# A change to a kernel

A Trainium2 kernel in Tile. Each change is traced through the code before it is run; then its result is given, and at the end why.

## The inputs

From the reference program:

~~~python
D_MODEL = 1024
BATCH = 1
SEQ = 2048
DEPTH = 1
DEC_BATCH = 8
DEC_SEQ = 16
PAST_LEN = 512
CHUNK = 64
Q_BLOCK = 128
DA_HEADS = 4
DA_HEAD_DIM = 64
DA_WIDTH = DA_HEADS * 2 * DA_HEAD_DIM
DN_HEADS = 4
DN_HEAD_DIM = 128
DN_WIDTH = DN_HEADS * DN_HEAD_DIM
CONV_WIDTH = 4
REL_BUCKETS = 32
REL_MAX_DIST = 128
IN_WIDTH = 4 * DA_WIDTH + 4 * DN_WIDTH + 2 * DN_HEADS + 2 * D_MODEL
DEEPNORM_ALPHA = (2.0 * DEPTH) ** 0.25
DEEPNORM_BETA = (8.0 * DEPTH) ** -0.25
LN_EPS = 1e-5
NORM_EPS = 1e-6
kernel_name = "diffattn_gdn_gated_merge_streaming_step"
F32 = jnp.float32
_first_inputs = setup_inputs
_narrow_inputs = setup_inputs
~~~

The reference program's inputs, by name, type and shape:

~~~text
x_prompt: float32 [1, 2048, 1024]
x_sample: float32 [8, 16, 1024]
c_prompt: float32 [1, 1024]
c_sample: float32 [8, 1024]
cache_k: float32 [1, 8, 512, 4, 128]
cache_v: float32 [1, 8, 512, 4, 128]
state_conv: float32 [1, 8, 3, 1536]
state_delta: float32 [1, 8, 4, 128, 128]
w_ada: float32 [1, 1024, 3072]
b_ada: float32 [1, 3072]
w_in: float32 [1, 1024, 6152]
lam_q1: float32 [1, 64]
lam_k1: float32 [1, 64]
lam_q2: float32 [1, 64]
lam_k2: float32 [1, 64]
subln_w: float32 [1, 128]
conv_w: float32 [1, 4, 1536]
a_log: float32 [1, 4]
dt_bias: float32 [1, 4]
dn_norm_w: float32 [1, 128]
w_pa: float32 [1, 512, 1024]
w_pb: float32 [1, 512, 1024]
w_out: float32 [1, 1024, 1024]
ln_g: float32 [1, 1024]
ln_b: float32 [1, 1024]
rel_table: float32 [32, 4]
~~~

## The kernel

This version passes the check below. Parts that the changes do not touch are left out, as marked.

~~~python
import heapq
import math
from contextlib import ExitStack
import numpy as np
import concourse.bass as bass
import concourse.tile as tile
from concourse import mybir
from concourse._compat import with_exitstack
F32 = mybir.dt.float32
F32R = mybir.dt.float32r
BF16 = mybir.dt.bfloat16
I32 = mybir.dt.int32
AF = mybir.ActivationFunctionType
ALU = mybir.AluOpType
AX = mybir.AxisListType.X
PSUM = bass.MemoryType.PSUM
DRAM = bass.MemoryType.DRAM
P = 128
D = 1024
KD = D // P
SEQ = 2048
BLK = 512
NBLK = SEQ // BLK
NB = 8
DT = 16
PAST = 512
H = 4
NTOK = SEQ + NB * DT
ALPHA = 2.0 ** 0.25
LAM_INIT = 0.2
LN_EPS = 1e-5
NORM_EPS = 1e-6
BIG = 1.0e30
REL0 = 255
C_QA, C_KA, C_VA, C_GA = 0, 512, 1024, 1536
C_QB, C_KB, C_VB, C_Z, C_AB, C_MA, C_MB = 2048, 2560, 3072, 3584, 4096, 4104, 5128
BUFS = dict(g=10, e=10, wt=2, ao=2, u=6, vT=2, z=1, gg=1, a=5, vv=4, k4=6, kq=2, xc=2, h=16, w=6)
def _bucket(rel):
    n = abs(rel)
    b = n if n < 8 else 8 + sum(n >= t for t in (12, 16, 23, 32, 46, 64, 91))
    return b + (16 if rel > 0 else 0)
# ... lines 42 to 44 left out
    same = (j // DT) == (i // DT)
# ... lines 46 to 80 left out
_COFF, _CARR = _constants()
GD = (2, 2)
AD = [(0, 3), (1, 1), (1, 3), (2, 3)]
RD = 4.2
RB = 0.0
NG = 8.0
WL = 0.7
HH = 0.7
WS = 1
WN = 0
MG = 13.0
GO = 1
LS = 2.0
AHEAD = 100000
_NKEEP = _COFF["neg"][0]
@with_exitstack
def layer_kernel(
    ctx: ExitStack, tc: tile.TileContext,
    x_prompt, x_sample, c_prompt, c_sample, cache_k, cache_v, state_conv, state_delta,
    w_ada, b_ada, w_in, lam_q1, lam_k1, lam_q2, lam_k2, subln_w, conv_w, a_log, dt_bias,
    dn_norm_w, w_pa, w_pb, w_out, ln_g, ln_b, rel_table, const_in,
    y_prompt, y_sample, nk_p, nv_p, ncv_p, ndl_p, nk_s, nv_s, ncv_s, ndl_s,
):
    nc = tc.nc
    x_rows = x_prompt.rearrange("b s d -> (b s) d")
    xs_rows = x_sample.rearrange("b s d -> (b s) d")
    y_rows = y_prompt.rearrange("b s d -> (b s) d")
    ys_rows = y_sample.rearrange("b s d -> (b s) d")
    W = w_in[0]
    dram = ctx.enter_context(tc.tile_pool(name="dram", bufs=1, space=DRAM))
    cp = ctx.enter_context(tc.tile_pool(name="cp", bufs=1))
    sm = ctx.enter_context(tc.tile_pool(name="sm", bufs=2))
    wk = ctx.enter_context(tc.tile_pool(name="wk", bufs=1))
    ps = ctx.enter_context(tc.tile_pool(name="ps", bufs=2, space=PSUM))
    V, S, G = nc.vector, nc.scalar, nc.gpsimd
    class Tensor:
        def __init__(self):
            self.us = 0.0
        def matmul(self, out, lhsT, rhs, **kw):
            n = math.prod(rhs.shape[1:])
            rows = 1 if rhs.dtype == BF16 or (rhs.dtype == F32R and n >= 256) else 4
            share = 4 if out.shape[0] <= 32 else 2 if out.shape[0] <= 64 else 1
            self.us += max(rows * n / 2400.0, 0.1) / share
            return nc.tensor.matmul(out, lhsT=lhsT, rhs=rhs, **kw)
        def transpose(self, out, in_, identity):
            self.us += 0.11
            return nc.tensor.transpose(out, in_, identity)
    T = Tensor()
    def ps_pp():
        return ps.tile([P, 512], F32, tag="pp", name="pp_t", bufs=2)
    def ps_t():
        return ps.tile([P, 512], F32, tag="t", name="t_t", bufs=3)
    def ps_v():
        return ps.tile([P, 512], F32, tag="v", name="v_t", bufs=1)
    def ps_g():
        return ps.tile([P, 512], F32, tag="g", name="g_t", bufs=2)
    def tl(tag, name, shape=(P, 512), dt=F32):
        return wk.tile(list(shape), dt, tag=tag, name=name, bufs=BUFS[tag])
    def t4(tag, name, nt=4):
        return tl(tag, name, (P, 4, P))[:, :nt]
    def k4(name):
        return tl("k4", name, (P, 2, 512), F32R)
    def small(n, tag, dt=F32, bufs=None):
        return sm.tile([P, n], dt, tag=tag, name=tag, **({"bufs": bufs} if bufs else {}))
    def bc(ap, n):
        return ap.unsqueeze(2).to_broadcast([ap.shape[0], ap.shape[1], n])
    def rsqrt(x, n, tag):
        yi = small(n, tag + "_i", I32)
        y = small(n, tag + "_y")
        t = small(n, tag + "_t")
        V.tensor_scalar(yi, x.bitcast(I32), 1, -1, ALU.logical_shift_right, ALU.bitwise_xor)
        V.tensor_scalar(y.bitcast(I32), yi, 1597463008, None, ALU.add)
        for _ in range(3):
            V.scalar_tensor_tensor(t, in0=y, scalar=-0.5, in1=y, op0=ALU.mult, op1=ALU.mult)
            V.tensor_tensor(t, in0=t, in1=x, op=ALU.mult)
            V.scalar_tensor_tensor(y, in0=t, scalar=1.5, in1=y, op0=ALU.add, op1=ALU.mult)
        return y
    cst = cp.tile([P, _NKEEP], F32, name="cst")
# ... lines 159 to 162 left out
    ones = cp.tile([P, 1], F32, name="ones")
    V.memset(ones, 1.0)
    def C(n, rows=P):
        o, w = _COFF[n]
        return cst[:rows, o:o + w]
    def Cd(n, rows=P):
        o, w = _COFF[n]
        return const_in[:rows, o:o + w]
    ident = C("ident")
    def ln_mean(x0, x1, mv, n):
        s6 = small(12, "ln_s")
        V.bn_stats(s6[:, 0:6], x0)
        V.bn_stats(s6[:, 6:12], x1)
        V.bn_aggr(mv[:, n, :], s6.rearrange("p (u s) -> p u s", s=6))
    def ln_stats(x0, x1, mv, r, n):
        ln_mean(x0, x1, mv, n)
        ve = small(1, "ln_v")
        V.tensor_scalar(ve, mv[:, n, 1:2], LN_EPS, None, ALU.add)
        V.tensor_copy(r[:, n:n + 1], rsqrt(ve, 1, "ln_r"))
    def ln_apply(x, mv, r, n):
        V.tensor_scalar(x, x, mv[:, n, 0:1], r[:, n:n + 1], ALU.subtract, ALU.mult)
    def rows_of(b, n):
        return xs_rows if n == 4 else x_rows[b * BLK + n * P:b * BLK + (n + 1) * P, :]
    stats = {}
    def new_stats(b):
        stats[b] = (small(10, "mv", bufs=2).rearrange("p (n s) -> p n s", s=2), small(5, "rs", bufs=2))
        return stats[b]
    cT = cp.tile([P, KD, 9], F32, name="cT")
    modT = cp.tile([P, 16, 9], F32, name="modT")
    cth = tl("kq", "cth", (P, D))[:9]
    S.activation(cth, call, AF.Tanh, scale=0.5)
    V.scalar_tensor_tensor(cth, in0=cth, scalar=1.0, in1=call, op0=ALU.add, op1=ALU.mult)
    pt = ps_t()
    for k in range(KD):
        T.transpose(pt[:, 16 * k:16 * k + 9], cth[:, k * P:(k + 1) * P], ident[:9, :9])
    S.activation(cT, pt[:, :128].rearrange("p (k r) -> p k r", r=16)[:, :, 0:9], AF.Copy, scale=0.5)
    def wide_c():
        cw_ = tl("wt", "cw_", (P, KD, 32))
        V.memset(cw_, 0.0)
        V.tensor_copy(cw_[:, :, 0:9], cT)
        return cw_
    def ada(cw_, n, tags):
        pa = ps_g()
        for k in range(KD):
            wa = tl(tags[k % len(tags)], "wa")
            nc.sync.dma_start(wa, w_ada[0][k * P:(k + 1) * P, n * 512:(n + 1) * 512])
            g_ = slice(32 * (k % 4), 32 * (k % 4) + 32)
            T.matmul(pa[g_, :], lhsT=cw_[:, k, :], rhs=wa, start=(k < 4), stop=(k >= 4))
        row = tl("u", "row")
        V.tensor_copy(row, pa)
        return row
    xt0 = []
    mv0, r0 = new_stats(0)
    for n in range(5):
        xt0.append([tl("e", "x0"), tl("e", "x1")])
    def first_rows():
        for n in range(5):
            for u in range(2):
                nc.sync.dma_start(xt0[n][u], rows_of(0, n)[:, u * 512:(u + 1) * 512])
    def first_norm():
        for n in range(5):
            ln_mean(xt0[n][0], xt0[n][1], mv0, n)
        ve = small(5, "ln_v5", bufs=1)
        V.tensor_scalar(ve, mv0[:, :, 1], LN_EPS, None, ALU.add)
        V.tensor_copy(r0, rsqrt(ve, 5, "ln_r5"))
    def first_apply(u):
        for n in range(5):
            ln_apply(xt0[n][u], mv0, r0, n)
    cw_ = wide_c()
    def modulation(n):
        ba = tl(("vT", "z", "gg", "ao")[n], "ba")[0:1]
        nc.sync.dma_start(ba, b_ada[0:1, n * 512:(n + 1) * 512])
        row = ada(cw_, n, "gga")
        pt = ps_v()
        for u in range(4):
            us = slice(u * P, (u + 1) * P)
            T.matmul(pt[:, 16 * u:16 * u + 9], lhsT=row[:, us], rhs=C("sel9"), start=True, stop=False)
            T.matmul(pt[:, 16 * u:16 * u + 9], lhsT=ba[:, us], rhs=ones[0:1].to_broadcast([1, 9]), start=False, stop=True)
        V.tensor_scalar(modT[:, 4 * n:4 * n + 4], pt[:, :64].rearrange("p (u r) -> p u r", r=16)[:, :, 0:9],
                        1.0 if n >= 2 else 0.0, None, ALU.add)
    negb = cp.tile([P, P], BF16, name="negb")
    cw = cp.tile([P, 4, 12], F32, name="cw")
    nexa = cp.tile([P, H], F32, name="nexa")
    dtb = cp.tile([P, H], F32, name="dtb")
    wab1 = cp.tile([P, KD, 16], F32R, name="wab1")
    wab2 = cp.tile([P, KD, 16], F32R, name="wab2")
# ... lines 249 to 261 left out
        pt = ps_g()
# ... lines 263 to 267 left out
    lam = cp.tile([P, 1], F32, name="lam")
    lamc = cp.tile([P, 2], F32, name="lamc")
    lamd = cp.tile([P, 1], F32, name="lamd")
    subw = cp.tile([P, 1], F32, name="subw")
    dnw = cp.tile([P, 1], F32, name="dnw")
    bias = cp.tile([P, H, 256], F32, name="bias")
    biasd = cp.tile([P, 144], F32, name="biasd")
    bv = []
    def setup_attn():
# ... lines 277 to 280 left out
        V.tensor_tensor(lamp, in0=lamv[:, 0::2, :], in1=lamv[:, 1::2, :], op=ALU.mult)
# ... lines 282 to 284 left out
        V.tensor_tensor(lam, in0=lams[:, 0:1], in1=lams[:, 1:2], op=ALU.subtract)
# ... lines 286 to 288 left out
        V.tensor_tensor(lamd, in0=C("cc")[:, 1:2], in1=lamc[:, 1:2], op=ALU.mult)
        V.tensor_tensor(lamd, in0=lamd, in1=C("cc")[:, 0:1], op=ALU.add)
# ... lines 291 to 298 left out
        for h in range(H):
            if h % 2 == 0:
                bv.append(tl("kq", "bv", (P, 2, 512)))
            pb = (ps_g, ps_pp)[h % 2]()
            T.matmul(pb[:, :384], lhsT=rtab[:, h:h + 1].to_broadcast([32, P]), rhs=oh, start=True, stop=True)
            V.tensor_copy(bv[h // 2][:, h % 2, :384], pb[:, :384])
    def place_bias():
        bscr = dram.tile([H, P, 384], F32, name="bscr")
        for h in range(H):
            nc.sync.dma_start(bscr[h], bv[h // 2][:, h % 2, :384])
        for h in range(H):
            src = bscr[h]
            nc.sync.dma_start(bias[:, h, :], bass.AP(tensor=src.tensor, offset=src.offset + 127, ap=[[383, P], [1, 256]]))
            for c in range(2):
                r0_ = 32 * h + 16 * c
                nc.sync.dma_start(biasd[r0_:r0_ + 16, :],
                                  bass.AP(tensor=src.tensor, offset=src.offset + 127, ap=[[383, 16], [1, 144]]))
        V.memset(bias[0:64, :, 192:256], -BIG)
    tscr = dram.tile([2, P, KD, NTOK], F32, name="tscr")
    ascr = dram.tile([2, P, H, NTOK], F32, name="ascr")
    gscr = dram.tile([9, D], F32, name="gscr")
    dec = {n: dram.tile([P, H, P], F32, name="dec_" + n) for n in ("q", "k", "g", "z", "xk", "xq", "xv", "v", "o")}
    lscr = [dram.tile([4, P, 16], F32, name=f"lscr{n}") for n in range(2)]
    dscr = [dram.tile([4, P, 16], F32, name=f"dscr{n}") for n in range(2)]
    gcs = [dram.tile([20, P], F32, name=f"gcs{b}") for b in range(NBLK)]
    kscr, vscr = {}, {}
    cnt = [0]
    halo = cp.tile([P, 12, 3], F32, name="halo")
    V.memset(halo, 0.0)
    state = cp.tile([P, H, P], F32, name="state")
    V.memset(state, 0.0)
    hts = {}
    def halves(x_, hi, lo, eng=G):
        V.tensor_copy(hi, x_)
        eng.tensor_tensor(lo, in0=x_, in1=hi, op=ALU.subtract)
    def next_rows(b, u):
        xs = [tl("au"[u], "xr") for _ in range(4)]
        for n in range(4):
            nc.sync.dma_start(xs[n], rows_of(b, n)[:, u * 512:(u + 1) * 512])
        for n in range(4):
            ln_apply(xs[n], *stats[b], n)
        return xs
    def half_h(b, u, hhi, hlo, xs):
        for k in range(4 * u, 4 * u + 4):
            pt = (ps_t, ps_pp)[k % 2]() if b == 0 else ps_pp()
            for n in range(4):
                T.transpose(pt[:, n * P:(n + 1) * P], xs[n][:, (k % 4) * P:(k % 4 + 1) * P], ident)
            h32 = tl("u", "h32")
            if k % 2 and b:
                V.tensor_scalar(h32, pt, modT[:, 8 + k, 0:1], modT[:, k, 0:1], ALU.mult, ALU.add)
            else:
                S.activation(h32, pt, AF.Identity, bias=modT[:, k, 0:1], scale=modT[:, 8 + k, 0:1])
            halves(h32, hhi[k][:, :512], hlo[k][:, :512], V if b == 0 and k % 2 else G)
            yield HH
        if b == 0:
            pt = ps_t()
            for n in range(4):
                T.transpose(pt[:, n * P:(n + 1) * P], xt0[4][u][:, n * P:(n + 1) * P], ident)
            h32 = tl("u", "h32")
            hd = h32.rearrange("p (n b t) -> p n b t", n=4, t=DT)
            m4 = lambda o: modT[:, o + 4 * u:o + 4 * u + 4, 1:9].unsqueeze(3).to_broadcast([P, 4, NB, DT])
            V.tensor_tensor(hd, in0=pt.rearrange("p (n b t) -> p n b t", n=4, t=DT), in1=m4(8), op=ALU.mult)
            V.tensor_tensor(hd, in0=hd, in1=m4(0), op=ALU.add)
            for n in range(4):
                halves(h32[:, n * P:(n + 1) * P], hhi[4 * u + n][:, 512:], hlo[4 * u + n][:, 512:])
    def new_h():
        return tuple([tl("h", "h" + w, (P, 640), F32R) for _ in range(KD)] for w in ("hi", "lo"))
    def make_h(b, x0):
        hts[b] = new_h()
        x1 = next_rows(b, 1)
        yield from half_h(b, 0, *hts[b], x0)
        yield from half_h(b, 1, *hts[b], x1)
        sig(("h", b), 2)
        yield 2
    def block_stats(b):
        mv, r = new_stats(b)
        for n in range(4):
            xs = [tl("u", "xs") for _ in range(2)]
            for u in range(2):
                nc.sync.dma_start(xs[u], rows_of(b, n)[:, u * 512:(u + 1) * 512])
            ln_stats(xs[0], xs[1], mv, r, n)
            yield
    steps = [(b, h) for b in range(NBLK) for h in range(H)]
    order = []
    m_alpha, m_beta = {}, {}
    for b in range(NBLK):
        rest = [(w, m) for m in range(KD) for w in range(2)]
        na, nbt = ((2, 2, 2, 2), (2, 2, 2, 2)) if b < NBLK - 1 else ((2, 2, 2, 2), (1, 2, 2, 3))
        for h in range(H):
            m_alpha[b, h] = [rest.pop(0) for _ in range(na[h])]
            m_beta[b, h] = [rest.pop(0) for _ in range(nbt[h])]
    bcol = lambda h: [c + h * P for c in (C_KB, C_QB, C_VB)]
    acol = lambda h: [c + h * P for c in (C_KA, C_QA, C_VA)]
    gcol = lambda h: [c + h * P for c in (C_GA, C_Z)]
    mcol = lambda ms: [(C_MA, C_MB)[w] + m * P for w, m in ms]
    order += bcol(0)
    for si, (b, h) in enumerate(steps):
        order += acol(h) + mcol(m_alpha[b, h] + m_beta[b, h][:GO]) + gcol(h) + mcol(m_beta[b, h][GO:])
        if si + 1 < len(steps):
            order += bcol(steps[si + 1][1])
    raws, pairs, kept = {}, {}, {}
    def new_pair():
        return tl("w", "whi", (P, KD, P), F32R), tl("w", "wlo", (P, KD, P), F32R)
    def split_w(raw, pair, key):
        k = 0
        for r in raw:
            whi, wlo = (w_[:, k:k + r.shape[1]] for w_ in pair)
            S.activation(whi, r, AF.Copy)
            V.tensor_tensor(wlo, in0=r, in1=whi, op=ALU.subtract)
            k += r.shape[1]
        kept[key] = [dram.tile([P, KD, P], F32R, name=f"wscr_{key}_{n}") for n in range(2)]
        for d, w_ in zip(kept[key], pair):
            nc.sync.dma_start(d.bitcast(F32), w_.bitcast(F32))
    def load_w(pair, key):
        for d, w_ in zip(kept[key], pair):
            nc.sync.dma_start(w_.bitcast(F32), d.bitcast(F32))
    def fetch(n):
        if n < len(order) and n not in raws and n not in pairs:
            if order[n] in kept:
                pairs[n] = new_pair()
                load_w(pairs[n], order[n])
            else:
                raws[n] = tl("w", "wraw", (P, KD, P))
                nc.sync.dma_start(raws[n], W[:, order[n]:order[n] + P].rearrange("(k p) c -> p k c", p=P))
    def split_n(n):
        if n < len(order):
            fetch(n)
            if n not in pairs:
                pairs[n] = new_pair()
                split_w([raws[n]], pairs[n], order[n])
            fetch(n + 1)
            fetch(n + 2)
    two = [("m", m) for m in range(KD)] + [("o", u, kk) for u in range(2) for kk in range(4)]
    def split_two(n):
        for key in two[:n]:
            raw = [tl("u", "wraw2", (P, 4, P)) for _ in range(2)]
            for w in range(2):
                if key[0] == "m":
                    src = (w_pa, w_pb)[w][0][:, key[1] * P:(key[1] + 1) * P].rearrange("(k p) c -> p k c", p=P)
                else:
                    _, u, kk = key
                    src = w_out[0][(2 * kk + w) * P:(2 * kk + w + 1) * P, u * 512:(u + 1) * 512].rearrange("p (k c) -> p k c", c=P)
                nc.sync.dma_start(raw[w], src)
            split_w(raw, new_pair(), "_".join(map(str, key)))
        del two[:n]
    cur = [0]
    later = []
    def proj(b, evac):
        n0 = cur[0]
        cur[0] += 1
        split_n(n0)
        whi, wlo = pairs.pop(n0)
        hhi, hlo = hts[b]
        for si, (t0, n) in enumerate([(0, 320), (320, 320)] if b == 0 else [(0, 512)]):
            pa = ps_pp()
            q = 0
            for w_, x_ in ((whi, hhi), (whi, hlo), (wlo, hhi)):
                for k in range(KD):
                    T.matmul(pa[:, :n], lhsT=w_[:, k, :], rhs=x_[k][:, t0:t0 + n], start=(q == 0), stop=(q == 23))
                    q += 1
                    if q % 4 == 0 and q < 24:
                        yield
                    if q == 4 and si == 0:
                        split_n(n0 + 1)
                    if q == 8:
                        while later:
                            later.pop(0)()
            if n == 512:
                evac([(pa[:, :512], "m", slice(0, 512))])
            elif t0 == 0:
                evac([(pa[:, :320], "m", slice(0, 320))])
            else:
                evac([(pa[:, :192], "m", slice(320, 512)), (pa[:, 192:320], "d", slice(0, P))])
            yield
    def to_dec(name, h, src, scale=1.0):
        dd = tl("u", "dd")[:, :P]
        S.activation(dd, src, AF.Copy, scale=scale)
        nc.sync.dma_start(dec[name][:, h, :], dd)
    gts = {}
    def make_gates(b):
        hhi, hlo = hts[b]
        nt = 5 if b == 0 else 4
        ab = [tl("u", "abm")] + ([tl("u", "abd")] if b == 0 else [])
        for t0, n in ([(0, 320), (320, 320)] if b == 0 else [(0, 512)]):
            pa = ps_pp()
            for k in range(KD):
                T.matmul(pa[:16, :n], lhsT=wab1[:, k, :], rhs=hhi[k][:, t0:t0 + n], start=(k == 0), stop=False)
            for k in range(KD):
                T.matmul(pa[:16, :n], lhsT=wab2[:, k, :], rhs=hlo[k][:, t0:t0 + n], start=False, stop=(k == KD - 1))
            m = min(n, 512 - t0)
            V.tensor_copy(ab[0][:16, t0:t0 + m], pa[:16, :m])
            if m < n:
                V.tensor_copy(ab[1][:16, :P], pa[:16, m:n])
            yield 0.7
        pg = ps_pp()
        for t in range(nt):
            T.matmul(pg[:, t * 8:t * 8 + 8], lhsT=ab[t // 4][:16, (t % 4) * P:(t % 4 + 1) * P], rhs=C("sel", 16), start=True, stop=True)
        ps3 = pg[:, :nt * 8].rearrange("p (t c) -> p t c", c=8)
        gg = lambda tag, bufs=None: small(20, tag, bufs=bufs).rearrange("p (t h) -> p t h", h=H)[:, :nt]
        xa = gg("xa", 1)
        V.tensor_tensor(xa, in0=ps3[:, :, 0:4], in1=dtb.unsqueeze(1).to_broadcast([P, nt, H]), op=ALU.add)
        beta = gg("beta", 2)
        S.activation(beta, ps3[:, :, 4:8], AF.Tanh, scale=0.5)
        V.tensor_scalar(beta, beta, 0.5, 0.5, ALU.mult, ALU.add)
        ea = gg("ea", 1)
        S.activation(ea, xa, AF.Abs)
        S.activation(ea, ea, AF.Exp, scale=-1.0)
        u = gg("ua", 1)
        V.tensor_scalar(u, ea, 1.0, None, ALU.add)
# ... lines 508 to 510 left out
        V.tensor_scalar(d, u, -1.0, None, ALU.add)
        V.tensor_tensor(d, in0=ea, in1=d, op=ALU.subtract)
        V.reciprocal(u, u)
        V.tensor_tensor(d, in0=d, in1=u, op=ALU.mult)
        V.tensor_tensor(l1, in0=l1, in1=d, op=ALU.add)
        V.tensor_scalar(xa, xa, 0.0, None, ALU.max)
        V.tensor_tensor(l1, in0=l1, in1=xa, op=ALU.add)
        g = gg("g", 2)
        V.tensor_tensor(g, in0=l1, in1=nexa.unsqueeze(1).to_broadcast([P, nt, H]), op=ALU.mult)
        yield 5
        pc = ps_pp()
        T.matmul(pc[:, 0:16], lhsT=C("U"), rhs=g[:, 0:4, :], start=True, stop=True)
        T.matmul(pc[:, 32:48], lhsT=ones.to_broadcast([P, P]), rhs=g[:, 0:4, :], start=True, stop=True)
# ... lines 524 to 553 left out
    bout, aout, gout = {}, {}, {}
    def conv_silu(taps, x_, y, th, dst):
        V.tensor_scalar(y, x_(3), taps(3), None, ALU.mult)
        for j in range(3):
            V.scalar_tensor_tensor(y, in0=x_(j), scalar=taps(j), in1=y, op0=ALU.mult, op1=ALU.add)
        S.activation(th, y, AF.Tanh)
        V.scalar_tensor_tensor(dst, in0=th, scalar=1.0, in1=y, op0=ALU.add, op1=ALU.mult)
    def b_proj(b, h):
        si = steps.index((b, h))
        kq = tl("kq", "kq", (P, 2, 512))
        for dst, ci, nm in ((kq[:, 0], 4 + h, "xk"), (kq[:, 1], h, "xq"), (None, 8 + h, "xv")):
            if dst is None:
                if si >= BUFS["vT"]:
                    yield ("prep", *steps[si - BUFS["vT"]])
                dst = vT = tl("vT", "vT")
            xc = tl("xc", "xc", (P, 3 + BLK))
            V.tensor_copy(xc[:, 0:3], halo[:, ci, :])
            def ev(parts, xc=xc, nm=nm):
                for p_, k, sl in parts:
                    if k == "m":
                        S.activation(xc[:, 3 + sl.start:3 + sl.stop], p_, AF.Copy)
                    else:
                        to_dec(nm, h, p_)
            yield from proj(b, ev)
            V.tensor_copy(halo[:, ci, :], xc[:, BLK:BLK + 3])
            conv_silu(lambda j: cw[:, j, ci:ci + 1], lambda j: xc[:, j:j + BLK], tl("u", "y"), tl("u", "th"), dst)
        bout[b, h] = dict(kq=kq, vT=vT)
        sig(("b", b, h), 5)
    def gate_proj(b, h):
        res = []
        si = steps.index((b, h))
        for tag, nm, ev_ in (("gg", "g", "attn"), ("z", "z", "gdn")):
            if si >= BUFS[tag]:
                yield (ev_, *steps[si - BUFS[tag]])
            g2 = tl(tag, nm + "2")
            def ev(parts, g2=g2, nm=nm):
                for p_, k, sl in parts:
                    n = sl.stop - sl.start
                    th = tl("u", "th")[:, :n]
                    S.activation(th, p_, AF.Tanh, scale=0.5)
                    if k == "m":
                        V.scalar_tensor_tensor(g2[:, sl], in0=th, scalar=1.0, in1=p_, op0=ALU.add, op1=ALU.mult)
                    else:
                        V.scalar_tensor_tensor(th, in0=th, scalar=1.0, in1=p_, op0=ALU.add, op1=ALU.mult)
                        nc.sync.dma_start(dec[nm][:, h, :], th)
            yield from proj(b, ev)
            res.append(g2)
        gout[b, h] = res
        sig(("gate", b, h), 2)
    def gdn_prep(src, sl, rows_, negm, alloc, res):
# ... lines 604 to 608 left out
        pt = ps_g()
# ... lines 610 to 617 left out
        V.tensor_tensor(dcy, in0=dcy, in1=negm.unsqueeze(1).to_broadcast([P, nt, P]), op=ALU.add)
# ... lines 619 to 625 left out
        V.tensor_tensor(brk, in0=rk, in1=sl("beta"), op=ALU.mult)
        brk2 = small(4, "brk2")[:, :nt]
        V.tensor_tensor(brk2, in0=brk, in1=rk, op=ALU.mult)
# ... lines 629 to 643 left out
        b16 = lambda n: wk.tile([P, 256], F32, tag=n, name=n, bufs=1)[:32]
        slot = cnt[0] % 2
# ... lines 646 to 653 left out
        V.scalar_tensor_tensor(l16, in0=l32[:, :, 16:32], scalar=C("em")[:, 1:2], in1=l16, op0=ALU.mult, op1=ALU.add)
# ... lines 655 to 657 left out
        tb = b16("tb").rearrange("p (i c) -> p i c", c=16)
# ... lines 659 to 667 left out
        V.tensor_tensor(irk, in0=ke, in1=rk, op=ALU.mult)
        kdx = small(4, "kdx")[:, :nt]
        V.tensor_tensor(kdx, in0=rk, in1=sl("kx"), op=ALU.mult)
        yield 1.0
        pt = ps_g()
# ... lines 673 to 679 left out
        pt = ps_g()
# ... lines 681 to 683 left out
        V.tensor_tensor(vs, in0=r3(pt), in1=bc(irk, P), op=ALU.mult)
        yield 1.0
        G.tensor_tensor(kt, in0=kt, in1=bc(kdx, P), op=ALU.mult)
# ... lines 687 to 753 left out
    def sumsq(src, acc):
        jk = wk.tile([P, P], F32, tag="jk", name="jk", bufs=1)
        S.activation(jk, src, AF.Square, accum_out=acc)
    def norm_gate(ob, ms, eps, scale, gate, nt, tag, store, ps_x, wait=None):
        me = small(4, tag + "me")[:, :nt]
        if isinstance(eps, float):
# ... lines 760 to 763 left out
        V.tensor_tensor(ob, in0=ob, in1=bc(r, P), op=ALU.mult)
# ... lines 765 to 767 left out
        gate = gate()
        pt = ps_x()
# ... lines 770 to 772 left out
        V.scalar_tensor_tensor(dst, in0=pt[:, :nt * P], scalar=scale, in1=gate, op0=ALU.mult, op1=ALU.mult)
        store(dst)
        yield
    def gdn_state(h, b, bo, gt, pr):
# ... lines 777 to 779 left out
        for t in range(4):
            ts_ = slice(t * P, (t + 1) * P)
            st = lambda n: wk.tile([P, P], F32, tag="st", name=n, bufs=3)
# ... lines 783 to 809 left out
    def gdn_decode():
        gt = gts[0]
        slots = [t4("g", f"d{n}") for n in range(10)]
# ... lines 813 to 815 left out
        st = lambda n: wk.tile([P, P], F32, tag="st", name=n, bufs=3)
# ... lines 817 to 821 left out
        pt = ps_g()
# ... lines 823 to 826 left out
        V.tensor_tensor(bm4, in0=C("bmask")[:, 0:4], in1=C("bmask")[:, 4:8], op=ALU.add)
# ... lines 828 to 864 left out
        def load(h):
            for u in range(2):
                nc.sync.dma_start(s0[h][u], state_delta[0, 4 * u:4 * u + 4, h].rearrange("b d e -> d b e"))
# ... lines 868 to 900 left out
        def update(h):
            V.tensor_tensor(vx, in0=vn[:, h, :].unsqueeze(1).to_broadcast([P, 4, P]), in1=bc(bm4, P), op=ALU.mult)
            yield 0.8
            for u in range(2):
                half = slice(64 * u, 64 * u + 64)
                pu = ps_g()
                T.matmul(pu, lhsT=pr["kd"][half, h, :], rhs=vx[half], start=True, stop=True)
                V.tensor_tensor(s0[h][u], in0=s0[h][u], in1=pu.rearrange("p (b e) -> p b e", e=P), op=ALU.add)
                nc.sync.dma_start(ndl_s[0, 4 * u:4 * u + 4, h].rearrange("b d e -> d b e"), s0[h][u])
            if h + 2 < H:
                load(h + 2)
# ... lines 912 to 920 left out
    def a_proj(b, h):
        kst, qh, ql = k4("kst"), k4("qh"), k4("ql")
        def ev(main, other, scale=1.0):
            def f(parts):
                for p_, k, sl in parts:
                    if k == "m":
                        S.activation(main[:, sl], p_, AF.Copy, scale=scale)
                    else:
                        other(p_)
            return f
        def stack(src):
            hi, lo = tl("a", "hi", dt=F32R), tl("a", "lo", dt=F32R)
            halves(src, hi, lo)
            return hi, lo
        def dma_rows(dst, r, c, src):
            nc.sync.dma_start(dst[64 * r:64 * r + 64, c, :].bitcast(F32), src[64 * c:64 * c + 64, :].bitcast(F32))
        def rows(src, dst, out):
            pt = ps_pp()
            for t in range(4):
                T.transpose(pt[:, t * P:(t + 1) * P], src[:, t * P:(t + 1) * P], ident)
            S.activation(dst, pt.rearrange("p (t d) -> p t d", d=P), AF.Copy)
            nc.sync.dma_start(out[0, 0, b * BLK:(b + 1) * BLK, h, :].rearrange("(t p) c -> p t c", p=P), dst)
        def drow(src, outs, also=None):
            pt = ps_pp()
            T.transpose(pt[:, :P], src, ident)
            r = tl("u", "ddr")[:, :P]
            S.activation(r, pt[:, :P], AF.Copy)
            nc.sync.dma_start(outs[0, :, :, h, :].rearrange("b t c -> (b t) c"), r)
            if also is not None:
                nc.sync.dma_start(also, r)
        dtile = {}
        def keep(nm):
            def f(p_):
                d = tl("u", "dd" + nm)[:, :P]
                S.activation(d, p_, AF.Copy)
                if nm == "k":
                    nc.sync.dma_start(dec["k"][:, h, :], d)
                dtile[nm] = d
            return f
# ... lines 960 to 968 left out
        if b < NBLK - 1:
            kscr[h, b] = dram.tile([P, 2, BLK], F32R, name=f"kscr{h}_{b}")
# ... lines 971 to 981 left out
        def v_rows():
            rows(v32, vr, nv_p)
            if b == 0:
                drow(dtile["v"], nv_s, dec["v"][:, h, :])
            if b < NBLK - 1:
                vscr[h, b] = dram.tile([P, 4, P], F32, name=f"vscr{h}_{b}")
                nc.sync.dma_start(vscr[h, b], vr)
            aout[b, h] = dict(kst=kst, qh=qh, ql=ql, vr=vr)
            sig(("a", b, h), 2)
        later.append(v_rows)
    def attn_parts(i):
        nk, n0 = (i + 1) * P, max(0, (i - 1) * P)
        res = []
        for c0 in range(0, nk, 512):
            e = min(nk, c0 + 512)
            f = min(e, max(c0, n0))
            if f > c0:
                res.append((c0 // 512, c0, f - c0, None))
            if e > f:
                res.append((c0 // 512, f, e - f, f - n0 + (P if i == 0 else 0)))
        return res
# ... lines 1003 to 1070 left out
            def weigh(kb):
                e1, e2 = ee[kb, 0], ee[kb, 1]
                for n, (pb, c0, pw, _) in enumerate(parts):
                    if pb == kb:
                        sl = slice(c0 - 512 * kb, c0 - 512 * kb + pw)
                        V.tensor_scalar(e1[:, sl], e1[:, sl], coef(0, n), None, ALU.mult)
                        V.scalar_tensor_tensor(e1[:, sl], in0=e2[:, sl], scalar=coef(1, n), in1=e1[:, sl], op0=ALU.mult, op1=ALU.add)
            def transposed(kb):
                e1 = ee[kb, 0]
                w = min(512, st["nk"] - kb * 512)
                pt = ps_t()
                for u in range(w // P):
                    T.transpose(pt[:, u * P:(u + 1) * P], e1[:, u * P:(u + 1) * P], ident)
                wt = tl("wt", "wt")
                (S.copy if kb % 2 == 0 else V.tensor_copy)(wt[:, :w], pt[:, :w])
                return wt, w, clock[0] + T.us + WL * LS
# ... lines 1087 to 1126 left out
    def some(gen, n):
        for _ in range(n):
            try:
                yield next(gen)
            except StopIteration:
                return
# ... lines 1133 to 1214 left out
    def attn_decode_out():
        oa = t4("ao", "oad")
        nc.sync.dma_start(oa, dec["o"])
        gd = t4("wt", "gd")
        nc.sync.dma_start(gd, dec["g"])
        yield 4
        ms = small(4, "ams")
        for h in range(H):
            sumsq(oa[:, h, :], ms[:, h:h + 1])
        yield 2.0
        yield from norm_gate(oa, ms, LN_EPS, subw, lambda: gd.rearrange("p h t -> p (h t)"), 4, "a",
                             lambda d: nc.sync.dma_start(ascr[0][:, :, SEQ:NTOK], d.rearrange("p (h t) -> p h t", h=H)), ps_t)
    def m_proj(b, ms):
        for w, m in ms:
            def ev(parts, w=w, m=m):
                for p_, k, sl in parts:
                    n = sl.stop - sl.start
                    th = tl("u", "tm")[:, :n]
                    S.activation(th, p_, AF.Tanh, scale=0.5)
                    t0 = b * BLK + sl.start if k == "m" else SEQ
                    nc.sync.dma_start(tscr[w, :, m, t0:t0 + n], th)
            yield from proj(b, ev)
    clock = [0.0]
    done = {}
    def sig(key, lat=0.0):
        done[key] = clock[0] + T.us + lat
    def plan(*streams):
        live = [[g, 0.0, None] for g in streams]
        while live:
            def when(s):
                return s[1] if s[2] is None else max(s[1], done.get(s[2], math.inf))
# ... lines 1246 to 1252 left out
            try:
                v = next(s[0])
                s[1] = clock[0] + T.us
                if isinstance(v, tuple):
                    s[2] = v
                elif v:
                    s[1] += v * LS
            except StopIteration:
                live.remove(s)
    def gate_rows():
        pt = ps_pp()
        T.transpose(pt[:36, :P], halo.rearrange("p n r -> p (n r)"), ident)
        hl = tl("u", "hl")[:36, :P]
        V.tensor_copy(hl, pt[:36, :P])
        for n in range(12):
            nc.sync.dma_start(ncv_p[0, 0][:, n * P:(n + 1) * P], hl[3 * n:3 * n + 3, :])
        cw_ = wide_c()
        for u in range(2):
            ba = tl("u", "ba")[:9]
            nc.sync.dma_start(ba, b_ada[0:1, (4 + u) * 512:(5 + u) * 512].to_broadcast([9, 512]))
            row = ada(cw_, 4 + u, "u")
            pt = ps_pp()
            T.matmul(pt[:9], lhsT=C("sel9"), rhs=row, start=True, stop=True)
            V.tensor_tensor(ba, in0=pt[:9], in1=ba, op=ALU.add)
            V.tensor_scalar(ba, ba, 0.5, None, ALU.mult)
            nc.sync.dma_start(gscr[:, u * 512:(u + 1) * 512], ba)
            yield
    def phase_two():
        def wide(tag, tag2, src):
            res = [tl(tag, "wide"), tl(tag2, "wide")]
            for u in range(2):
                nc.scalar.dma_start(res[u], src[:, u * 512:(u + 1) * 512].to_broadcast([P, 512]))
            return res
        lng = wide("xc", "xc", ln_g[0:1, :])
        lnb = wide("z", "gg", ln_b[0:1, :])
        gate_p = tl("kq", "gate", (P, 2, 512))
        nc.scalar.dma_start(gate_p.rearrange("p u c -> p (u c)"), gscr[0:1, :].to_broadcast([P, D]))
        gate_d = tl("kq", "gate", (P, 2, 512))
        for s in range(NB):
            nc.scalar.dma_start(gate_d[DT * s:DT * s + DT].rearrange("p u c -> p (u c)"), gscr[1 + s:2 + s, :].to_broadcast([DT, D]))
        blocks = [(0, 512), (512, 512), (1024, 512), (1536, 384), (1920, 256)]
        for c0, n in blocks:
# ... lines 1295 to 1297 left out
            for w in range(2):
                for h in range(H):
# ... lines 1300 to 1303 left out
                    lo = tl("h", "alo", (P, 640), F32R)[:, :n]
                    G.tensor_tensor(lo, in0=raw, in1=hi, op=ALU.subtract)
                    ax.append((hi, lo))
            mx = []
# ... lines 1308 to 1338 left out
            def normed(t):
                z = zs[t]
                mv, r = small(2, "fmv").unsqueeze(1), small(1, "frs")
                ln_stats(z[0], z[1], mv, r, 0)
                r0_ = c0 + t * P
                dst = ys_rows if r0_ == SEQ else y_rows[r0_:r0_ + P, :]
                for u in range(2):
                    V.scalar_tensor_tensor(z[u], in0=z[u], scalar=mv[:, 0, 0:1], in1=lng[u], op0=ALU.subtract, op1=ALU.mult)
                for u in range(2):
                    V.scalar_tensor_tensor(z[u], in0=z[u], scalar=r, in1=lnb[u], op0=ALU.mult, op1=ALU.add)
                    nc.scalar.dma_start(dst[:, u * 512:(u + 1) * 512], z[u])
            def w_last(k):
                hi, lo = (tl("h", n, (P, 640), F32R)[:, :512] for n in ("wlh", "wll"))
                for d, w_ in zip(kept[f"o_1_{k // 2}"], (hi, lo)):
                    nc.sync.dma_start(w_.bitcast(F32), d[:, k % 2 * 4:k % 2 * 4 + 4].rearrange("p k c -> p (k c)").bitcast(F32))
                return hi, lo
            ws = []
            for u in range(2):
                def w_rows(kk):
                    hi, lo = k4("woh"), k4("wol")
                    for d, w_ in zip(kept[f"o_{u}_{kk}"], (hi, lo)):
                        nc.sync.dma_start(w_.rearrange("p k c -> p (k c)").bitcast(F32), d.rearrange("p k c -> p (k c)").bitcast(F32))
                    return hi, lo
                ys = [(ps_t, ps_t, ps_t, ps_v)[t]() for t in range(nt)]
                def product(t, k, hi, lo):
                    ts_ = slice(t * P, (t + 1) * P)
                    xh, xl = mx[k]
                    T.matmul(ys[t], lhsT=xh[:, ts_], rhs=hi, start=(k == 0), stop=False)
                    T.matmul(ys[t], lhsT=xh[:, ts_], rhs=lo, start=False, stop=False)
                    T.matmul(ys[t], lhsT=xl[:, ts_], rhs=hi, start=False, stop=(k == KD - 1))
                def residual(t):
                    gate = gate_d if c0 + t * P == SEQ else gate_p
                    tmp = tl("wt", "tmp")
                    V.tensor_tensor(tmp, in0=ys[t], in1=gate[:, u, :], op=ALU.mult)
                    V.scalar_tensor_tensor(zs[t][u], in0=zs[t][u], scalar=ALPHA, in1=tmp, op0=ALU.mult, op1=ALU.add)
# ... lines 1374 to 1394 left out
    def bulk():
        hts[0] = new_h()
        modulation(0)
        first_rows()
# ... lines 1399 to 1403 left out
        modulation(1)
        for _ in half_h(0, 0, *hts[0], [x[0] for x in xt0[:4]]):
            pass
        first_apply(1)
        modulation(3)
        fetch(0)
        for _ in half_h(0, 1, *hts[0], [x[1] for x in xt0[:4]]):
            pass
        sig(("h", 0), 2)
# ... lines 1413 to 1416 left out
        for si, (b, h) in enumerate(steps):
            if si:
                yield ("attn scores", *steps[si - 1])
            yield from a_proj(b, h)
            yield from m_proj(b, m_alpha[b, h])
            if b:
                split_two(2 if b == 1 else 1)
            if h == 2 and b + 1 < NBLK:
                yield from block_stats(b + 1)
            if GO:
                yield from m_proj(b, m_beta[b, h][:GO])
            yield from gate_proj(b, h)
            if h == H - 1 and b + 1 < NBLK:
                x0 = next_rows(b + 1, 0)
            yield from m_proj(b, m_beta[b, h][GO:])
            if si + 1 < len(steps):
                nb_, nh_ = steps[si + 1]
                if nb_ != b:
                    yield from make_h(nb_, x0)
                if si:
                    yield ("state", *steps[si - 1])
                yield from b_proj(nb_, nh_)
        yield from gate_rows()
        for n in ("attn scores", "state"):
            yield (n, *steps[-1])
        yield from phase_two()
    def gates():
        for b in range(NBLK):
            yield ("h", b)
            yield from make_gates(b)
    def gdn():
        g4 = lambda name: t4("g", name)
        for b, h in steps:
            yield ("b", b, h)
            yield ("gates", b)
            bo = bout.pop((b, h))
            pr = {}
            kq, vT, gt = bo["kq"], bo["vT"], gts[b]
            def src(n, t):
                ts_ = slice(t * P, (t + 1) * P)
                return kq[:, 0:2, ts_] if n is None else vT[:, ts_] if n == 2 else kq[:, n, ts_]
            rows_ = gcs[b][0:16].rearrange("(t h) i -> h t i", h=H)[h:h + 1].to_broadcast([P, 4, P])
            yield from gdn_prep(src, lambda n: gt[n][:, 0:4, h], rows_, negb, g4, pr)
            sig(("prep", b, h))
# ... lines 1461 to 1465 left out
    def attention():
        for b, h in steps:
            yield ("a", b, h)
            yield from attn(b, h)
            if (b, h) in AD:
                yield from attn_decode(AD.index((b, h)))
                if (b, h) == AD[-1]:
                    yield from attn_decode_out()
    plan(gates(), gdn(), attention(), bulk())
ENGINES = {mybir.EngineType.PE: "PE", mybir.EngineType.Activation: "ACT", mybir.EngineType.DVE: "DVE",
           mybir.EngineType.Pool: "POOL", mybir.EngineType.SP: "SP"}
HOP = dict(PE=350.0, ACT=200.0, DVE=200.0, POOL=240.0, SP=65.0)
LEAD = dict(ACT=95.0, DVE=79.0, POOL=61.0)
ISSUE = 380.0
DMA_FIRST, DMA_LAST = 700.0, 2500.0
WINDOW = 3413.0
class Work:
    def __init__(self, name, i, eng):
        self.name, self.eng, self.dma = name, eng, i.opcode == "DMACopy"
        self.outs, self.ins = ([self.access(a) for a in side if getattr(a, "bass_ap", None) is not None] for side in (i.outs, i.ins))
        self.transfer, self.port, self.cells = 0.0, False, None
        self.busy, self.last = self.cost(i)
    @staticmethod
    def access(a):
        ap, t = a.bass_ap.ap, a.bass_ap.tensor
        run = 1
        for step, n in reversed(list(ap)):
            if n != 1 and step != run:
                break
            run *= n
        return t.name, a.dtype, ap[0][1], math.prod(s[1] for s in ap[1:]), getattr(t, "space", None) != PSUM, 4 * run
# ... lines 1497 to 1530 left out
def arrange(nc, tc, names, ahead):
# ... lines 1532 to 1535 left out
        if eng is not None and i.opcode not in ("UnconditionalBranch", "Call") and i.outs:
            work.append(Work(n, i, eng))
    at = {w.name: k for k, w in enumerate(work)}
    N = len(work)
    pre, post = [0] * N, [[] for _ in work]
    def edge(a, b, sync):
        pre[b] += 1
        post[a].append((b, sync))
# ... lines 1544 to 1547 left out
    tiles = {t.name: t for t in tc.tiles}
# ... lines 1549 to 1587 left out
    after = [[] for _ in work]
    for tag, ms in by_tag.items():
        ms = sorted(ms)
        for (_, m), (k, _) in zip(ms, ms[room[tag]:]):
# ... lines 1592 to 1608 left out
    taken, live, held = dict.fromkeys(room, 0), dict.fromkeys(room, 0), {}
    order = {e: [] for e in HOP}
# ... lines 1611 to 1614 left out
    def wake(tag):
        for k in held.pop(tag, ()):
            heapq.heappush(now_[work[k].eng], rank[k])
# ... lines 1618 to 1702 left out
_INS = ['x_prompt', 'x_sample', 'c_prompt', 'c_sample', 'cache_k', 'cache_v', 'state_conv', 'state_delta',
        'w_ada', 'b_ada', 'w_in', 'lam_q1', 'lam_k1', 'lam_q2', 'lam_k2', 'subln_w', 'conv_w', 'a_log', 'dt_bias',
        'dn_norm_w', 'w_pa', 'w_pb', 'w_out', 'ln_g', 'ln_b', 'rel_table']
_OUTS = [(1, SEQ, D), (NB, DT, D), (1, 1, SEQ, H, P), (1, 1, SEQ, H, P), (1, 1, 3, 1536), (1, 1, H, P, P),
         (1, NB, DT, H, P), (1, NB, DT, H, P), (1, NB, 3, 1536), (1, NB, H, P, P)]
def kernel(**inputs):
    import concourse.bacc as _bacc
    from concourse.bass_utils import run_bass_kernel_spmd as _run
    def program(order=None):
        nc = _bacc.Bacc("TRN2", target_bir_lowering=False, num_devices=1)
        arrays, args = {}, []
        for name, a in [(n, np.ascontiguousarray(inputs[n])) for n in _INS] + [("const", _CARR)]:
            arrays[f"in_{name}_dram"] = a
            args.append(nc.dram_tensor(f"in_{name}_dram", a.shape, mybir.dt.from_np(a.dtype), kind="ExternalInput").ap())
        for i, shape in enumerate(_OUTS):
            args.append(nc.dram_tensor(f"out_{i}_dram", shape, F32, kind="ExternalOutput").ap())
        before = set(nc.inst_names())
        with tile.TileContext(nc, schedule_with_timeline_sim=True) as tc:
            layer_kernel(tc, *args)
            names = [n for n in nc.inst_names() if n not in before]
            if order is not None:
                for ns in order.values():
                    for a, b in zip(ns, ns[1:]):
                        tc.add_manual_dep(nc.get_inst_by_name(b), a,
                                          mybir.DependencyInfo(mybir.DependencyClass.NoSync, mybir.DependencyReason.SCHED_ONLY))
        return nc, tc, names, arrays
    nc, tc, names, _ = program()
# ... lines 1730 to 1733 left out
~~~

## The check

Each version is built for the chip and then run in the instruction-level simulator with its race detector on. The run must end, and the outputs must be finite and agree with the reference within bounds. A version can fail by a data race, a semaphore race, a deadlock, NaN or inf, wrong values, a read of memory that it has not written, or a refusal by the build. The simulator fills memory that was never written with NaN and refuses most reads of bytes that still belong to an earlier tile. Tile gives a tile its slot at its first write; tiles of one tag take their slots in the order in which the code first writes them, while other ready work may be reordered; a deadlock over slots is found when the kernel is built. The race detector takes semaphore waits and drains, with what follows from them, as order. Queue order serves between TensorE's matmuls and transposes, except in the row-tile case below; on another engine it does not order a compute instruction's write after an earlier compute instruction's read, whatever the distance. It also counts as data races, when nothing orders them, two engines on one PSUM bank and 32-partition quadrant, reads included; two matmuls from different row tiles of one tiling mode into one bank and quadrant; and two Pool instructions in which different Q7 cores both read or both write the same 16 partitions, the cores being counted from each operand's start partition. A wait on an engine's compute instruction covers its earlier compute instructions. Most reads of SBUF or PSUM bytes last written under another tensor's name are refused, padding included.

## Change 1, to the kernel above

~~~diff
--- before.py
+++ after.py
@@ -196,8 +196,8 @@
     for k in range(KD):
         T.transpose(pt[:, 16 * k:16 * k + 9], cth[:, k * P:(k + 1) * P], ident[:9, :9])
     S.activation(cT, pt[:, :128].rearrange("p (k r) -> p k r", r=16)[:, :, 0:9], AF.Copy, scale=0.5)
-    def wide_c():
-        cw_ = tl("wt", "cw_", (P, KD, 32))
+    def wide_c(tag="wt"):
+        cw_ = tl(tag, "cw_", (P, KD, 32))
         V.memset(cw_, 0.0)
         V.tensor_copy(cw_[:, :, 0:9], cT)
         return cw_
@@ -331,24 +331,30 @@
     def halves(x_, hi, lo, eng=G):
         V.tensor_copy(hi, x_)
         eng.tensor_tensor(lo, in0=x_, in1=hi, op=ALU.subtract)
-    def next_rows(b, u):
-        xs = [tl("au"[u], "xr") for _ in range(4)]
-        for n in range(4):
-            nc.sync.dma_start(xs[n], rows_of(b, n)[:, u * 512:(u + 1) * 512])
-        for n in range(4):
-            ln_apply(xs[n], *stats[b], n)
+    def next_h(b):
+        mv, r = stats[b]
+        xs = []
+        for k in range(KD):
+            x_ = tl("aaaaaxxu"[k].replace("x", "xc"), "xk")
+            nc.sync.dma_start(x_.rearrange("p (n c) -> p n c", c=P),
+                              x_rows[b * BLK:(b + 1) * BLK, k * P:(k + 1) * P].rearrange("(n p) c -> p n c", p=P))
+            xs.append(x_)
+        for k, x_ in enumerate(xs):
+            pt = ps_pp()
+            for n in range(4):
+                ln_apply(x_[:, n * P:(n + 1) * P], mv, r, n)
+                T.transpose(pt[:, n * P:(n + 1) * P], x_[:, n * P:(n + 1) * P], ident)
+            S.activation(x_, pt, AF.Identity, bias=modT[:, k, 0:1], scale=modT[:, 8 + k, 0:1])
+            yield HH
         return xs
     def half_h(b, u, hhi, hlo, xs):
         for k in range(4 * u, 4 * u + 4):
-            pt = (ps_t, ps_pp)[k % 2]() if b == 0 else ps_pp()
+            pt = (ps_t, ps_pp)[k % 2]()
             for n in range(4):
                 T.transpose(pt[:, n * P:(n + 1) * P], xs[n][:, (k % 4) * P:(k % 4 + 1) * P], ident)
             h32 = tl("u", "h32")
-            if k % 2 and b:
-                V.tensor_scalar(h32, pt, modT[:, 8 + k, 0:1], modT[:, k, 0:1], ALU.mult, ALU.add)
-            else:
-                S.activation(h32, pt, AF.Identity, bias=modT[:, k, 0:1], scale=modT[:, 8 + k, 0:1])
-            halves(h32, hhi[k][:, :512], hlo[k][:, :512], V if b == 0 and k % 2 else G)
+            S.activation(h32, pt, AF.Identity, bias=modT[:, k, 0:1], scale=modT[:, 8 + k, 0:1])
+            halves(h32, hhi[k][:, :512], hlo[k][:, :512], V if k % 2 else G)
             yield HH
         if b == 0:
             pt = ps_t()
@@ -363,11 +369,11 @@
                 halves(h32[:, n * P:(n + 1) * P], hhi[4 * u + n][:, 512:], hlo[4 * u + n][:, 512:])
     def new_h():
         return tuple([tl("h", "h" + w, (P, 640), F32R) for _ in range(KD)] for w in ("hi", "lo"))
-    def make_h(b, x0):
-        hts[b] = new_h()
-        x1 = next_rows(b, 1)
-        yield from half_h(b, 0, *hts[b], x0)
-        yield from half_h(b, 1, *hts[b], x1)
+    def make_h(b, xs):
+        hts[b] = hhi, hlo = new_h()
+        for k in range(KD):
+            S.activation(hhi[k][:, :512], xs[k], AF.Copy)
+            V.tensor_tensor(hlo[k][:, :512], in0=xs[k], in1=hhi[k][:, :512], op=ALU.subtract)
         sig(("h", b), 2)
         yield 2
     def block_stats(b):
@@ -452,17 +458,19 @@
         for si, (t0, n) in enumerate([(0, 320), (320, 320)] if b == 0 else [(0, 512)]):
             pa = ps_pp()
             q = 0
-            for w_, x_ in ((whi, hhi), (whi, hlo), (wlo, hhi)):
-                for k in range(KD):
-                    T.matmul(pa[:, :n], lhsT=w_[:, k, :], rhs=x_[k][:, t0:t0 + n], start=(q == 0), stop=(q == 23))
-                    q += 1
-                    if q % 4 == 0 and q < 24:
-                        yield
-                    if q == 4 and si == 0:
-                        split_n(n0 + 1)
-                    if q == 8:
-                        while later:
-                            later.pop(0)()
+            products = [(w_, x_, k) for w_, x_ in ((whi, hhi), (whi, hlo), (wlo, hhi)) for k in range(KD)]
+            if n0 % 48 in (0, 47):
+                products = [products[8 * p + k] for k in range(KD) for p in range(3)]
+            for w_, x_, k in products:
+                T.matmul(pa[:, :n], lhsT=w_[:, k, :], rhs=x_[k][:, t0:t0 + n], start=(q == 0), stop=(q == 23))
+                q += 1
+                if q % 4 == 0 and q < 24:
+                    yield
+                if q == 4 and si == 0:
+                    split_n(n0 + 1)
+                if q == 8:
+                    while later:
+                        later.pop(0)()
             if n == 512:
                 evac([(pa[:, :512], "m", slice(0, 512))])
             elif t0 == 0:
@@ -483,7 +491,6 @@
             pa = ps_pp()
             for k in range(KD):
                 T.matmul(pa[:16, :n], lhsT=wab1[:, k, :], rhs=hhi[k][:, t0:t0 + n], start=(k == 0), stop=False)
-            for k in range(KD):
                 T.matmul(pa[:16, :n], lhsT=wab2[:, k, :], rhs=hlo[k][:, t0:t0 + n], start=False, stop=(k == KD - 1))
             m = min(n, 512 - t0)
             V.tensor_copy(ab[0][:16, t0:t0 + m], pa[:16, :m])
@@ -1259,18 +1266,30 @@
                     s[1] += v * LS
             except StopIteration:
                 live.remove(s)
-    def gate_rows():
+    def halo_rows():
         pt = ps_pp()
         T.transpose(pt[:36, :P], halo.rearrange("p n r -> p (n r)"), ident)
         hl = tl("u", "hl")[:36, :P]
         V.tensor_copy(hl, pt[:36, :P])
         for n in range(12):
             nc.sync.dma_start(ncv_p[0, 0][:, n * P:(n + 1) * P], hl[3 * n:3 * n + 3, :])
-        cw_ = wide_c()
+        yield
+    def gate_rows():
+        cw_ = wide_c("u")
         for u in range(2):
+            cs = slice((4 + u) * 512, (5 + u) * 512)
+            pa = ps_pp()
+            for k in range(0, KD, 2):
+                wa = tl("w", "wa2", (P, 2, 512))
+                nc.sync.dma_start(wa, w_ada[0][k * P:(k + 2) * P, cs].rearrange("(k p) c -> p k c", p=P))
+                for i in range(2):
+                    g_ = slice(32 * ((k + i) % 4), 32 * ((k + i) % 4) + 32)
+                    T.matmul(pa[g_, :], lhsT=cw_[:, k + i, :], rhs=wa[:, i], start=(k < 4), stop=(k >= 4))
+            row = tl("u", "row")
+            V.tensor_copy(row, pa)
+            yield
             ba = tl("u", "ba")[:9]
-            nc.sync.dma_start(ba, b_ada[0:1, (4 + u) * 512:(5 + u) * 512].to_broadcast([9, 512]))
-            row = ada(cw_, 4 + u, "u")
+            nc.sync.dma_start(ba, b_ada[0:1, cs].to_broadcast([9, 512]))
             pt = ps_pp()
             T.matmul(pt[:9], lhsT=C("sel9"), rhs=row, start=True, stop=True)
             V.tensor_tensor(ba, in0=pt[:9], in1=ba, op=ALU.add)
@@ -1425,18 +1444,20 @@
                 yield from block_stats(b + 1)
             if GO:
                 yield from m_proj(b, m_beta[b, h][:GO])
+            if (b, h) == (NBLK - 1, 1):
+                yield from gate_rows()
             yield from gate_proj(b, h)
             if h == H - 1 and b + 1 < NBLK:
-                x0 = next_rows(b + 1, 0)
+                xs = yield from next_h(b + 1)
             yield from m_proj(b, m_beta[b, h][GO:])
             if si + 1 < len(steps):
                 nb_, nh_ = steps[si + 1]
                 if nb_ != b:
-                    yield from make_h(nb_, x0)
+                    yield from make_h(nb_, xs)
                 if si:
                     yield ("state", *steps[si - 1])
                 yield from b_proj(nb_, nh_)
-        yield from gate_rows()
+        yield from halo_rows()
         for n in ("attn scores", "state"):
             yield (n, *steps[-1])
         yield from phase_two()
~~~

### Trace

1. The hunks, in order.
 - `wide_c(tag="wt")`: the `cw_` tile (256 fp32 columns) may now come from another tag.
 - `next_rows` becomes the generator `next_h`: eight `xk` tiles, five from tag `a`, two from `xc`, one from `u`, and PSUM tag `pp`.
 - `half_h`: its `b != 0` branches go.
 - `make_h`: takes finished tiles and writes `hhi`/`hlo` in tag `h`, on ACT and DVE.
 - `proj`: 24 products as a list, permuted when `n0 % 48 in (0, 47)`.
 - `make_gates`: the two k loops merge into one.
 - `gate_rows` is split. `halo_rows` stays at the end; the new `gate_rows` uses tag `u` for `cw_`, tag `w` for `wa2` (P, 2, 512), and tag `pp` for `pa` and `pt`.
 - `bulk`: `gate_rows` moves to (b, h) = (3, 1), between the first beta `m_proj` and `gate_proj`; `next_h` runs under `yield from`.

2. `wide_c("u")`. `cw_` is 8*32*4 = 1024 bytes per partition, within the 2048 of a `u` slot. `V.memset(cw_, 0.0)` writes all of it and `tensor_copy` fills columns 0..8 before any matmul reads it. `cT` is persistent in `cp`. It occupies one of six `u` slots until the second column group's matmuls. The other `u` tiles of `gate_rows` (`row`, `ba`) are short-lived, so five slots remain for flow. The contents are sound.

3. `next_h`. The string "aaaaaxxu" gives k = 0..4 `a`, 5 and 6 `xc`, 7 `u`. `BUFS` has a=5, xc=2, u=6, so the eight tiles fit simultaneously. For k=0, the DMA writes the tile as (p, 4, 128) from rows `(n p)`, so slice n holds token rows n*128+p for columns 0..127. `ln_apply` uses statistics n, which match those rows. The transpose puts feature p on partitions and tokens n*128.. on the free axis. `S.activation(x_, pt, ...)` then overwrites `x_`; all four transposes have to read first, and `pt` is their output, so the dependency holds. k=7 uses `modT[:, 7]` and `modT[:, 15]`, inside 16. Could holding these tiles starve the intervening `m_proj(b, m_beta[b, h][GO:])`? That projection uses `w`, `pp` and `u`, with five `u` slots left, so it proceeds; `b_proj`, which needs `xc`, comes after `make_h` reads the tiles.

4. `make_h`. `new_h` needs 16 `h` slots, all held by the old block. The first writes alternate hhi[0], hlo[0], hhi[1], ... The last old projection is index 3 + 3*12 + 9 - 1 = 47, and the first new one is 48. With the permutation the products run per k as (whi,hhi), (whi,hlo), (wlo,hhi): `products[8*p + k]` gives p=0,1,2 at each k. Start is at q=0 and stop at q=23, so the sum covers the same 24 terms. The old readers do not depend on the new tiles. For b >= 1 only columns 0..511 are read (`[(0, 512)]`), and all of those are written.

5. `make_gates`. The merged loop starts at k=0 with wab1 and stops at k=7 with wab2; all 16 terms remain in one accumulation group, in one bank. Only the order of rounding changes.

6. New `gate_rows`, operands. `wa2` is 2*512*4 = 4096 bytes, the same as `(P, KD, P)` in tag `w`. For k=0, i=0,1 the outputs are partitions 0..31 and 32..63 with start; k=2 gives 64..127; k=4, 6 return with stop. Each output starts at 0, 32, 64 or 96, and the full 128-row contraction keeps one row tile. The Trainium skill puts a zero region at bank times written quadrant, so the four starts do not clear one another. Values are as in `ada`.

7. New `gate_rows`, tag `w`. Which `w` tiles are live when it is reached? Let n0 be the projection of `m_beta[3, 1][:1]`. Every column was stored in `kept` during block 0, so `fetch` takes `pairs[n] = new_pair()`, two `w` tiles per index. During proj(n0), `if q == 4 and si == 0: split_n(n0 + 1)` calls `fetch(n0+1)`, `fetch(n0+2)`, `fetch(n0+3)`. All four indices stay below the order length of 192. Hence the code has emitted the loads of pairs n0+1, n0+2 and n0+3 before `gate_rows`: six tiles, and `BUFS["w"]` is 6.

8. Is one of those six free before `wa2` is written? First writes in `w` run in code order: n0, n0+1, n0+2, then the pair of `split_two(1)`, then n0+3, then `wa2`. Proj(n0) releases pair n0; the `split_two` pair takes those slots, is stored by DMA and releases them; n0+3 then takes them. The six slots now hold pairs n0+1, n0+2 and n0+3. Their only readers are the matmuls of proj(n0+1), proj(n0+2) and proj(n0+3). Proj(n0+1) is the first projection in `gate_proj`, after `gate_rows` in code. So the first `wa2` DMA waits for matmuls of proj(n0+1).

9. Could the scheduler bring proj(n0+1) forward? Its weights and `h` tiles are ready. Its output is `pa = ps_pp()`, tag `pp`. `gate_rows` has its own `pa = ps_pp()`, whose first write is the matmul with `rhs=wa[:, i]`, earlier in code. Tiles of one tag are first written in code order, so proj(n0+1)'s `pa` may not be written until `gate_rows`' `pa` has been. Having two `pp` slots does not help, because the order and not the room is what blocks. The `yield` in `gate_rows` comes only after the first column group is complete, and no other printed stream consumes those weight pairs.

10. The cycle is therefore: `wa2` load -> a `w` slot -> matmuls of proj(n0+1) -> first write of its `pp` tile -> first write of `gate_rows`' `pp` tile -> the matmul reading `wa2`. Was the same shape already present with `split_two`? Its pair also queues behind six held tiles, but its writers are ACT and DVE into `w`, with raw tiles in `u`; it places nothing in `pp` ahead of proj(n0+1), so that wait resolves. The former `gate_rows` loaded weights through `u` after every projection, which met no held pairs. The cycle is new.

11. Remaining places. `halo_rows` is a generator through its `yield`; it keeps the transpose and stores. `gscr` is written in (3, 1) and read in `phase_two`, in program order under Tile's tracking. The left-out parts of `bulk` and `phase_two` do not touch the cycle; the left-out lines of `arrange` only order instructions and add no slots.

12. Weighing. The value paths hold. The slot cycle of steps 7 to 10 does not rest on timing: the look-ahead of three pairs fills all six `w` slots on every schedule that respects the first-write order. The forecast is a slot deadlock, found when the kernel is built.

Verdict before the run: it deadlocks (chance of passing: 7 in 100).

### Result

The version deadlocked.

~~~text
DeadlockException: Deadlock detected!
Tile xc_20540 (needed by I-20541, InstTensorCopy from kernel.py::577) is waiting for a slot of tag 'xc' (without tag= or offset=, a tile's tag is its name) of pool 'wk' (bufs=2); all of that tag's slots are held by xc_20378, xc_20456.
Tile wa2_19682 (needed by I-19683, InstDMACopy from kernel.py::1284) is waiting for a slot of tag 'w' of pool 'wk' (bufs=6); all of that tag's slots are held by whi_19415, whi_19490, whi_19613, wlo_19416, wlo_19491, wlo_19614.
Tile tb_22703 (needed by I-22704, InstDMACopy from kernel.py::666) is waiting for a slot of tag 'tb' (without tag= or offset=, a tile's tag is its name) of pool 'wk' (bufs=1); all of that tag's slots are held by tb_21497.
If the tiles on a line above must be live at the same time, raise bufs= for their tag or give some of them another tag.
  line 1750, in kernel: nc, tc, names, _ = program()
  line 1741, in program: with tile.TileContext(nc, schedule_with_timeline_sim=True) as tc:
~~~

## Trying a fix

Steps 7 to 10 found this: `wa2_19682` waits for tag `w` (bufs=6), held by three `whi`/`wlo` pairs, the last `whi_19613`/`wlo_19614`. The repair must delay the third pair, order index 166, fetched by `split_n(164)`, until after `gate_rows`.

~~~diff
--- before.py
+++ after.py
@@ -434,5 +434,6 @@
                 split_w([raws[n]], pairs[n], order[n])
             fetch(n + 1)
-            fetch(n + 2)
+            if n != 164:
+                fetch(n + 2)
     two = [("m", m) for m in range(KD)] + [("o", u, kk) for u in range(2) for kk in range(4)]
     def split_two(n):
~~~

Pairs 164 and 165 now hold four `w` slots, and the slots of pair 163, lent to `split_two` and then stored, serve the `wa2` tiles. `split_n(165)` fetches 166 after `gate_rows` in code. The projections then release the `xc` wait. The count 164 rests on `order`: 3 + 144 + 11 + 6. A second fault after (3, 1), in tags `u`, `tb` or a left-out line, remains the risk, but the other waits look downstream. Chance of passing: 83 in 100.

The patched version passed the check.

The run confirms that leaving pair 166 unfetched frees the slots `wa2` needs, and that no later fault was hidden; the patched version was not run on a chip. It cures the fault, but "must delay the third pair" is too strong: the unchanged kernel's `gate_rows` loaded through tag `u`. One pair's look-ahead across `gate_rows` is given up. The literal 164 needs mending wherever `order`, `GO` or the call's place changes.

## Why change 1 failed

The case is decided by the first-write order given with the check, together with `w=6` in `BUFS`: a tile waiting for a slot cannot be served by readers whose own PSUM tile comes, in the first-write order of one tag, after a tile whose first write is the waiting tile's consumer. The message does not name tag `pp`; that link rests on this order and on the printed code. Before the change, `gate_rows` loaded its weights through `u` after all the projections, so no pair fetched ahead stood in front of them.

On a chip. The build stops while the instructions are being ordered, so no program exists and nothing reaches a chip.

The trace in hindsight. The forecast was right. Steps 7 to 10 decided it, and the message settled the slot count and the waiter. Recounted: order length 4*48 = 192, last index of block 0 equal to 47, five `a` plus two `xc` plus one `u` tiles, 16 terms in `make_gates`. Step 11 rested on left-out lines in saying that `bulk`, `phase_two` and `arrange` do not touch the cycle. The trace did not foresee `xc` and `tb` as further waiters. The patched version passed with nothing changed in those tags, so both waits followed from the stall.

To carry over. When a load moves into a tag already filled by a look-ahead queue, list the tiles fetched before it in code and check that enough of their slots are released by readers that need nothing which itself waits for the new load. A PSUM tile that follows, in its tag's first-write order, a tile whose first write is the load's consumer is such a need.
